# A change to a kernel

A Trainium2 kernel in Tile. Each change is traced through the code before it is run; then its result is given, and at the end why.

## The inputs

From the reference program:

~~~python
D_MODEL = 1024
BATCH = 1
SEQ = 2048
DEPTH = 1
HEAD_DIM = 64
GLA_WIDTH = 3 * D_MODEL // 8
HGRN_WIDTH = 3 * D_MODEL // 8
MLSTM_WIDTH = D_MODEL - GLA_WIDTH - HGRN_WIDTH
GLA_HEADS = GLA_WIDTH // HEAD_DIM
GLA_DK = HEAD_DIM // 2
GLA_GATE_RANK = 16
GLA_GATE_TAU = 16.0
HGRN_HEADS = HGRN_WIDTH // HEAD_DIM
HGRN_DK = HEAD_DIM
MLSTM_HEADS = MLSTM_WIDTH // HEAD_DIM
MLSTM_CONV = 4
D_FF = 4 * D_MODEL
CHUNK = 64
EPS = 1e-6
IN_SPLITS = (GLA_HEADS * GLA_DK, GLA_HEADS * GLA_DK, GLA_WIDTH, GLA_GATE_RANK, GLA_WIDTH,
             HGRN_HEADS * HGRN_DK, HGRN_HEADS * HGRN_DK, HGRN_WIDTH, HGRN_WIDTH,
             2 * MLSTM_WIDTH, MLSTM_WIDTH, MLSTM_HEADS, MLSTM_HEADS, MLSTM_WIDTH)
D_IN = sum(IN_SPLITS)
IN_OFFSETS = tuple(int(o) for o in np.cumsum(IN_SPLITS)[:-1])
kernel_name = 'hybrid_gla_hgrn2_mlstm_adaln_trunk'
_first_inputs = setup_inputs
_narrow_inputs = setup_inputs
~~~

The reference program's inputs, by name, type and shape:

~~~text
x: float32 [1, 2048, 1024]
c: float32 [1, 1024]
w_ada: float32 [1, 1024, 6144]
b_ada: float32 [1, 6144]
norm_mix: float32 [1, 1024]
norm_mlp: float32 [1, 1024]
w_in: float32 [1, 1024, 3736]
gla_w_gate: float32 [1, 16, 192]
gla_b_gate: float32 [1, 192]
gla_norm: float32 [1, 64]
hgrn_lb_logits: float32 [1, 384]
hgrn_norm: float32 [1, 64]
mlstm_conv: float32 [1, 4, 512]
mlstm_gate_b: float32 [1, 8]
mlstm_norm: float32 [1, 256]
w_out: float32 [1, 1024, 1024]
w_ff1: float32 [1, 1024, 4096]
w_ff2: float32 [1, 4096, 1024]
final_norm: float32 [1024]
~~~

## The kernel

This version passes the check below. Parts that the changes do not touch are left out, as marked.

~~~python
import numpy as np
from contextlib import ExitStack
import concourse.bass as bass
from concourse import mybir
F32 = mybir.dt.float32
F32R = mybir.dt.float32r
AF = mybir.ActivationFunctionType
ALU = mybir.AluOpType
AX = mybir.AxisListType
PSUM = bass.MemoryType.PSUM
DRAM = bass.MemoryType.DRAM
P = 128
S = 2048
D = 1024
KT = D // P
TQ = 512
NQ = S // TQ
EPS = 1e-6
NEG = -1e30
GW, HW_, MW = 384, 384, 256
OFF = {}
_o = 0
# ... lines 23 to 27 left out
D_IN = _o
GROUPS = [("f", (("hf", 0, 384),)),
# ... lines 30 to 37 left out
GN = [sum(e - b for _, b, e in g) for _, g in GROUPS]
class _K:
    pass
def _chain(gens):
    for g in gens:
        yield from g
def _layout(inp):
# ... lines 45 to 58 left out
    gains = np.concatenate([np.tile(f("gla_norm")[0], 6), np.tile(f("hgrn_norm")[0], 6),
# ... lines 60 to 78 left out
PC_C, PC_B, PC_NM, PC_NF, PC_FN, PC_G, PC_CV = 0, 8, 56, 64, 72, 80, 88
def trunk(ctx, tc, I, out, stage=9):
    nc = tc.nc
    V, A, G, T = nc.vector, nc.scalar, nc.gpsimd, nc.tensor
# ... lines 83 to 85 left out
    pool = lambda name, bufs=1, **k: ctx.enter_context(tc.tile_pool(name=name, bufs=bufs, **k))
# ... lines 87 to 90 left out
    mpx, ipx = ExitStack(), ExitStack()
    mpool = lambda name, bufs: mpx.enter_context(tc.tile_pool(name=name, bufs=bufs, side="right"))
    m1 = mpool("m1", 1)
    wp = pool("wp")
    ipool = ipx.enter_context(tc.tile_pool(name="ip", bufs=1))
    cst = cp.tile([P, 652], F32, name="cst")
# ... lines 97 to 101 left out
    pc = cp.tile([P, 104], F32, name="pc")
    dma(out=pc, in_=I["pc"])
    gateb = cp.tile([4, 2], F32, name="gateb")
    dma(out=gateb, in_=I["gateb"])
    wgate = cp.tile([17, 192], F32, name="wgate")
    dma(out=wgate, in_=I["wgate"])
    mod = cp.tile([P, 48], F32, name="mod")
    A1 = cp.tile([P, 16], F32, name="A1")
    cond = cp.tile([P, 8], F32, name="cond")
    epsb = cp.tile([P, 1], F32, name="epsb")
    V.memset(epsb, EPS)
    R = _K()
    R.zq = [dp.tile([TQ, 3, 576], F32, name=f"zq{q}") for q in range(NQ)]
    R.zv = [dp.tile([TQ, 1024], F32, name=f"zv{q}") for q in range(NQ)]
    R.zg = [dp.tile([TQ, 1024], F32, name=f"zg{q}") for q in range(NQ)]
    R.zm = [dp.tile([4, P, TQ], F32, name=f"zm{q}") for q in range(NQ)]
    gm = [cp.tile([P, 2, 128], F32, name=f"gm{i}") for i in range(NQ)]
# ... lines 119 to 121 left out
    def ahead():
        return tc.high_priority(offset=lead[0])
    def mm(ps, l, r, start, stop):
        T.matmul(out=ps, lhsT=l, rhs=r, start=start, stop=stop)
    def late():
        return tc.high_priority(offset=-LATE)
    def mm_late(ps, l, r, start, stop):
        with late():
            T.matmul(out=ps, lhsT=l, rhs=r, start=start, stop=stop)
    def tr_late(**k):
        with late():
            T.transpose(**k)
    def ln_exp(after):
        with tc.issue_after(after.ins):
            p_ = A.preload_act_table_set("natural_log_exp_and_others")
        return tc.issue_after(p_.ins)
    def split(hi, lo, src):
        A.copy(out=hi, in_=src)
        V.tensor_tensor(out=lo, in0=src, in1=hi.bitcast(F32), op=ALU.subtract)
    def weights(src, n, lp=None):
        with ahead():
            raw = wp.tile([P, 1024], F32, tag="raw", name="raw", bufs=2)
            r = raw[:, 0:n]
            dma(out=r, in_=src)
            wt = (lp or wp).tile([P, 2, 1024], F32R, tag="wt", name="wt", bufs=4 if lp else 3)
            split(wt[:, 0, 0:n], wt[:, 1, 0:n], r)
        return wt[:, :, 0:n]
    def ring():
        return wp.tile([P, 2, TQ], F32R, tag="ht", name="ht", bufs=10)
    def m5(shape=(P, TQ)):
        return wp.tile(list(shape), F32, tag="m5", name="m5", bufs=4)
    def stat(tag, bufs):
        return wp.tile([P, TQ], F32, tag=tag, name=tag, bufs=bufs)
    def modulate(hi, lo, src, rs, a_, b_):
        V.scalar_tensor_tensor(out=src, in0=src, scalar=a_, in1=rs, op0=ALU.mult, op1=ALU.mult)
        A.activation(out=hi, in_=src, func=AF.Identity, bias=b_)
        V.scalar_tensor_tensor(out=lo, in0=src, scalar=b_, in1=hi.bitcast(F32), op0=ALU.add, op1=ALU.subtract)
    def sq_acc(sm, src, first):
        if first:
            return A.activation(out=sm, in_=src, func=AF.Square)
        sq = m5()[:, 0:src.shape[-1]]
        last = A.activation(out=sq, in_=src, func=AF.Square)
        V.scalar_tensor_tensor(out=sm, in0=sm, scalar=EPS / 7 * KT, in1=sq, op0=ALU.add, op1=ALU.add)
        return last
    def newton(x, y, t, scale):
        V.tensor_scalar(out=x, in0=x, scalar1=scale, scalar2=EPS, op0=ALU.mult, op1=ALU.add)
        V.tensor_tensor(out=t, in0=y, in1=y, op=ALU.mult)
        V.scalar_tensor_tensor(out=t, in0=t, scalar=-0.5, in1=x, op0=ALU.mult, op1=ALU.mult)
        V.scalar_tensor_tensor(out=y, in0=t, scalar=1.5, in1=y, op0=ALU.add, op1=ALU.mult)
    def rstd(dst, sm, last):
        n = sm.shape[-1]
        ps = psd.tile([P, 512], F32, tag="psd", name="ps_ms")[:, 0:n]
        mm(ps, ones, sm, True, True)
        with ln_exp(last):
            A.activation(out=dst, in_=ps, func=AF.Ln, scale=1.0 / D)
            A.activation(out=dst, in_=dst, func=AF.Exp, scale=-0.5)
        V.tensor_tensor(out=sm, in0=dst, in1=dst, op=ALU.mult)
        V.scalar_tensor_tensor(out=sm, in0=ps, scalar=-0.5 / D, in1=sm, op0=ALU.mult, op1=ALU.mult)
        V.scalar_tensor_tensor(out=dst, in0=sm, scalar=1.5, in1=dst, op0=ALU.add, op1=ALU.mult)
    ada_tags, acc_tags = [], ["prod", "sdt", "alb"]
    def ada(m, o, n, slow=False):
        h, o_ = divmod(o, 512)
        kn, nt = 512 // n, n // P
        if slow:
            acc = stat("sm", 2)[:, 0:n]
        else:
            acc_tags.append(acc_tags.pop(0))
            acc = m1.tile([P, 512], F32, tag=acc_tags[-1], name="ada_acc")[:, 0:n]
        for k in range(0, KT, kn):
            if slow:
                w = m5((P, kn, n))
            else:
                ada_tags.append(ada_tags.pop(0))
                tag = ada_tags[-1]
                w = m1.tile([P, kn, n], F32, tag=tag, name="ada_w", bufs=3 if tag in ("blk", "zt") else 1)
            dma(out=w, in_=I["wada"][m, h, :, k:k + kn, o_:o_ + n])
            for j in range(k, k + kn):
                if j == 0:
                    V.tensor_scalar(out=acc, in0=w[:, 0, :], scalar1=cond[:, 0:1], scalar2=None, op0=ALU.mult)
                else:
                    V.scalar_tensor_tensor(out=acc, in0=w[:, j - k, :], scalar=cond[:, j:j + 1], in1=acc,
                                           op0=ALU.mult, op1=ALU.add)
            if slow and k % 2:
                yield
        yield
        psc = psm.tile([P, 512], F32, tag="psm", name="ps_ada")
        with tc.high_priority(offset=500):
            for j in range(nt):
                mm(psc[:, j:j + 1], acc[:, 128 * j:128 * j + 128], ones[:, 0:1], True, True)
        d = 8 * m + o // P
        V.tensor_tensor(out=mod[:, d:d + nt], in0=psc[:, 0:nt], in1=pc[:, PC_B + d:PC_B + d + nt], op=ALU.add)
        if m in (1, 4):
            oa, on = (o // P, PC_NM + o // P) if m == 1 else (8 + o // P, PC_NF + o // P)
            V.scalar_tensor_tensor(out=A1[:, oa:oa + nt], in0=mod[:, d:d + nt], scalar=1.0,
                                   in1=pc[:, on:on + nt], op0=ALU.add, op1=ALU.mult)
# ... lines 217 to 219 left out
    R.sd = [dp.tile([TQ, 576], F32, name=f"sd{q}") for q in range(NQ)]
    R.al = [dp.tile([4, 4, 128], F32, name=f"al{q}") for q in range(NQ)]
    R.zx = [dp.tile([P, KT, TQ], F32, name=f"zx{q}") for q in range(NQ)]
    SH = m1.tile([P, 3, 128], F32, name="SH")
    SG3 = m1.tile([P, 256], F32, name="SG3")
    SG4 = m1.tile([P, 128], F32, name="SG4")
    SC = m1.tile([P, 2, 130], F32, name="SC")
    zero = m1.tile([P, 384], F32R, name="zero")
    vaug = m1.tile([P, 4, 65], F32, name="vaug")
    mcar = m1.tile([4, 1], F32, name="mcar")
    Sd = m1.tile([P, 784], F32, name="Sd")
    for t_ in (SH, SG3, SG4, SC, mcar, Sd):
        G.memset(t_, 0.0)
    G.memset(vaug, 1.0)
    A.activation(out=zero, in_=cst[:, 0:384], func=AF.Copy, scale=0.0)
    def block_pass(q, s):
        o0, w0 = ((48 * s, 96), (48 * s, 96), (384, 48))[s]
        t = []
        for i in range(3):
            t.append(m1.tile([P, 16, 48], F32, tag="blk", name="blk", bufs=3))
            src = R.zq[q][:, i, o0:o0 + 4 * w0].rearrange("(b t) (g c) -> g b t c", t=16, c=w0)[:, :, :, 0:48]
            dma_m(out=t[i], in_=src)
        prod = m1.tile([P, 16, 48], F32, tag="prod", name="prod")
        sdt = Sd
        s49 = sdt.rearrange("p (j x) -> p j x", x=49)
        yield
        for d in range(16):
            n = 16 - d
            if d:
                V.tensor_tensor(out=t[1][:, 0:n, :], in0=t[1][:, 0:n, :], in1=t[2][:, d:16, :], op=ALU.mult)
            V.tensor_tensor(out=prod[:, 0:n, :], in0=t[1][:, 0:n, :], in1=t[0][:, d:16, :], op=ALU.mult)
            V.tensor_reduce(out=s49[:, 0:n, d:d + 33:16],
                            in_=prod[:, 0:n, :].rearrange("p j (u c) -> p j u c", c=16),
                            op=ALU.add, axis=AX.X)
            yield 0.15 * n + 0.2
        s48 = sdt[:, 0:768].rearrange("p (j x) -> p j x", x=48)
        for g in range(4):
            o = (6 * g + 3 * s) * 16 if s < 2 else 384 + 48 * g
            dma_m(out=R.sd[q][:, o:o + 48].rearrange("(b j) x -> b j x", j=16), in_=s48[32 * g:32 * g + 32])
        yield
    def gates(q):
        g = gm[q]
        li, y = g[:, 0, :], g[:, 1, :]
        w = lambda n, c=128: m1.tile([P, c], F32, tag="g_" + n, name="g_" + n)
        al, mt, b, be, lf, sm = w("al"), w("mt", 129), w("b"), w("be"), w("lf"), w("sm", 6)
        last = A.activation(out=al, in_=y, func=AF.Abs)
        V.tensor_scalar(out=lf, in0=y, scalar1=0.0, scalar2=None, op0=ALU.min)
        with ln_exp(last):
            A.activation(out=al, in_=al, func=AF.Exp, scale=-1.0)
            last = A.activation(out=al, in_=al, func=AF.Ln, bias=1.0)
        V.tensor_tensor(out=lf, in0=lf, in1=al, op=ALU.subtract)
        V.tensor_tensor_scan(out=b, data0=ones, data1=lf, initial=0.0, op0=ALU.mult, op1=ALU.add)
        V.memset(mt, 0.0)
        for n in range(4):
            r = slice(32 * n, 32 * n + 4)
            V.tensor_copy(out=mt[r, 0:1], in_=mcar if n == 0 else mt[32 * n - 32:32 * n - 28, 128:129])
            V.tensor_tensor_scan(out=mt[r, 1:129], data0=lf[r, :], data1=li[r, :], initial=mt[r, 0:1],
                                 op0=ALU.add, op1=ALU.max)
        V.tensor_copy(out=mcar, in_=mt[96:100, 128:129])
        yield
        V.tensor_tensor(out=al, in0=b, in1=mt[:, 1:129], op=ALU.subtract)
        V.tensor_tensor(out=be, in0=li, in1=b, op=ALU.subtract)
        for n in range(4):
            dma_m(out=R.al[q][n], in_=al[32 * n:32 * n + 4, :])
        ps = psm.tile([P, 512], F32, tag="psm", name="ps_g")
        tr = lambda i, t: tr_late(out=ps[:, 128 * i:128 * i + 128], in_=t, identity=ident)
        tr(0, be)
        V.tensor_tensor(out=sm[:, 0:1], in0=b[:, 127:128], in1=mt[:, 128:129], op=ALU.subtract)
        V.tensor_tensor(out=sm[:, 1:2], in0=sm[:, 0:1], in1=mt[:, 0:1], op=ALU.add)
        with ln_exp(last):
            A.activation(out=al, in_=al, func=AF.Exp, bias=mt[:, 0:1])
            A.activation(out=b, in_=mt[:, 1:129], func=AF.Exp, scale=-1.0)
            A.activation(out=lf, in_=be, func=AF.Exp, bias=sm[:, 0:1])
            A.activation(out=sm[:, 1:2], in_=sm[:, 1:2], func=AF.Exp)
        V.tensor_scalar(out=lf, in0=lf, scalar1=0.125, scalar2=None, op0=ALU.mult)
        V.tensor_scalar(out=sm[:, 2:6], in0=cst[:, 648:652], scalar1=sm[:, 1:2], scalar2=None, op0=ALU.mult)
        yield
        for i, t in ((1, al), (2, b), (3, lf)):
            tr(i, t)
        gT = m1.tile([P, 4, 4, 4], F32, tag="gT", name="gT", bufs=2)
        V.tensor_copy(out=gT, in_=ps.rearrange("p (i n x) -> p i n x", i=4, n=4)[:, :, :, 0:4])
        ps = psm.tile([P, 512], F32, tag="psm", name="ps_sc")
        for pr in range(2):
            mm_late(ps[:, 4 * pr:4 * pr + 4], cst[:, 392 + 128 * pr:520 + 128 * pr], sm[:, 2:6], True, True)
        sc = m1.tile([P, 2, 4], F32, tag="sc", name="sc", bufs=2)
        V.tensor_copy(out=sc, in_=ps[:, 0:8].rearrange("p (a c) -> p a c", a=2))
        R.gT, R.sc = gT, sc
        yield
    rows = lambda n: slice(128 * n, 128 * n + 128)
    def load_zt(q, n, L):
        L.zt = []
        for i in range(3):
            t = m1.tile([P, 576], F32, tag="zt", name="zt", bufs=3)
            dma_m(out=t, in_=R.zq[q][rows(n), i])
            L.zt.append(t)
    def load_v(q, n, L):
        L.v = m1.tile([P, 1024], F32, tag="v", name="v")
        dma_m(out=L.v, in_=R.zv[q][rows(n)])
    def load_qk(q, n, L):
        L.qk = m1.tile([P, 4, 128], F32, tag="mqk", name="mqk_t")
        dma_m(out=L.qk, in_=R.zm[q].rearrange("c p t -> p c t")[:, :, rows(n)])
    def load_al(q, n, L):
        L.al = m1.tile([P, 4, 128], F32, tag="alb", name="alb")
        dma_m(out=L.al, in_=R.al[q][n][None].to_broadcast([P, 4, 128]))
    def load_sd(q, n, L):
        L.sd = m1.tile([P, 576], F32, tag="sdt", name="sdt")
        dma_m(out=L.sd, in_=R.sd[q][rows(n)])
    def load_g(q, n, L):
        L.g = m1.tile([P, 1024], F32, tag="gate", name="gate")
        dma_m(out=L.g, in_=R.zg[q][rows(n)])
    def chunk(q, n, L, N):
        nxt = (lambda f: f(q, n + 1, N)) if N else (lambda f: None)
        pt = lambda nm: psm.tile([P, 512], F32, tag="psm", name=nm)
        X = m1.tile([P, 15, 128], F32, tag="X", name="X")
# ... lines 334 to 342 left out
        Q, K, F = X[:, 0:5, :], X[:, 5:10, :], X[:, 10:15, :]
        Tt = m1.tile([P, 640], F32, tag="Tt", name="Tt")
# ... lines 345 to 364 left out
        Q128 = m1.tile([P, 5, 128], F32, tag="Q128", name="Q128")
        K128 = m1.tile([P, 5, 128], F32, tag="K128", name="K128")
        t16 = Tl.rearrange("p (n h) -> p n h", h=2)
        Qv, Kv, Q32v = bl(Q, 16), bl(K, 16), bl(Q32, 16)
        K16 = m1.tile([P, 20, 16], F32, tag="K16", name="K16")
        K64 = m1.tile([P, 5, 64], F32, tag="K64", name="K64")
        Q64 = m1.tile([P, 5, 64], F32, tag="Q64", name="Q64")
# ... lines 372 to 394 left out
        last = A.copy(out=Q128[:, :, 0:32], in_=Q32[:, :, 0:32])
# ... lines 396 to 418 left out
        kw = m1.tile([P, 4, 64], F32, tag="sq", name="kw")
# ... lines 420 to 422 left out
        dsum = m1.tile([P, 12, 16], F32, tag="dsum", name="dsum")
# ... lines 424 to 427 left out
        td = m1.tile([P, 12, 8, 16], F32, tag="tm", name="td")
# ... lines 429 to 434 left out
        hi_ = m1.tile([P, 4, 65], F32, tag="hi_", name="hi_")
# ... lines 436 to 453 left out
        st = m1.tile([P, 56], F32, tag="st40", name="st40")
        den, mu, ss, rs = st[:, 0:4], st[:, 4:8], st[:, 8:24], st[:, 24:40]
# ... lines 456 to 464 left out
        sq = m1.tile([P, 6, 64], F32, tag="sq", name="sq")
# ... lines 466 to 471 left out
        for hs in ((0, 2, 4), (1, 3, 5), (6,), (7,), (8, 10), (9, 11)):
# ... lines 473 to 494 left out
        ku = m1.tile([P, 640], F32, tag="ku", name="ku")
# ... lines 496 to 514 left out
        sq = m1.tile([P, 6, 64], F32, tag="sq", name="sq")
# ... lines 516 to 536 left out
        sq = m1.tile([P, 6, 64], F32, tag="sq", name="sq")
        last = A.activation(out=sq, in_=pog[:, 0:384].rearrange("p (h c) -> p h c", c=64), func=AF.Square)
# ... lines 539 to 546 left out
    def chunk_out(q, n, L):
        pt = lambda nm: psm.tile([P, 512], F32, tag="psm", name=nm)
        poh, pog, h_, rs = L.parts
        hv = lambda t, o, k: t[:, o:o + 64 * k].rearrange("p (h c) -> p h c", c=64)
        mx = m1.tile([P, 1024], F32, tag="tm", name="mx")
# ... lines 552 to 573 left out
    def both(a, b):
        its = [a, b]
        while its:
            for g in list(its):
                try:
                    yield next(g)
                except StopIteration:
                    its.remove(g)
    def mix(q):
        Ls = [_K() for _ in range(4)]
        for f in (load_zt, load_qk, load_v):
            f(q, 0, Ls[0])
        yield from gates(q)
        load_al(q, 0, Ls[0])
        load_sd(q, 0, Ls[0])
        tail = iter(())
        for n in range(4):
            yield from both(chunk(q, n, Ls[n], Ls[n + 1] if n < 3 else None), tail)
            tail = chunk_out(q, n, Ls[n])
        yield from tail
    PASSES = ((0, 0), (0, 1), (1, 0))
    hist = cp.tile([P, 4, 3], F32, name="hist")
    V.memset(hist, 0.0)
    lb = ipool.tile([P, 2, 384], F32, name="lb")
    glT = ipool.tile([17, TQ], F32, name="glT")
    V.memset(glT, 1.0)
    def lower_bound():
        lbw = cp.tile([P, 4, 3], F32, name="lbw")
        lbd = dp.tile([2, 384], F32, name="lbd")
        dma_m(out=lbw[:, 0, :], in_=I["lbr"].rearrange("o (p j) -> (o p) j", p=P))
        V.tensor_tensor(out=lbw[:, 1, :], in0=lbw[:, 0, :], in1=lbw[:, 0, :], op=ALU.subtract)
        A.activation(out=lbw[:, 1, :], in_=lbw[:, 1, :], func=AF.Exp)
        V.reciprocal(out=lbw[:, 2, :], in_=lbw[:, 1, :])
        V.tensor_tensor(out=lbw[:, 0, :], in0=lbw[:, 1, :], in1=lbw[:, 2, :], op=ALU.mult)
        V.tensor_tensor(out=lbw[:, 2, :], in0=lbw[:, 0, :], in1=lbw[:, 0, :], op=ALU.subtract)
        V.tensor_scalar(out=lbw[:, 3, :], in0=lbw[:, 2, :], scalar1=-1.0, scalar2=1.0, op0=ALU.mult, op1=ALU.add)
        dma_m(out=lbd.rearrange("a (p j) -> p a j", p=P), in_=lbw[:, 2:4, :])
        dma_m(out=lb, in_=lbd[None].to_broadcast([P, 2, 384]))
    def load_x(q, k):
        xk = m5()
        dma(out=xk, in_=I["xq"][q, k])
        return xk
    def h_stats(xs):
        sm = stat("sm", 2)
        for k in range(KT):
            last = sq_acc(sm, xs(k), k == 0)
        rs = stat("rs", 1)
        rstd(rs, sm, last)
        return rs
    def h_k(k, xk, rs):
        ht = ring()
        modulate(ht[:, 0], ht[:, 1], xk, rs, A1[:, k:k + 1], mod[:, k:k + 1])
        return ht
    def inproj(q, hts, nxt):
        zq, zv, zg = R.zq[q], R.zv[q], R.zg[q]
        st_ = lambda n, tag="st", bufs=3: ipool.tile([P, n], F32, tag=tag, name=tag, bufs=bufs)
        def silu(out, src):
            A.activation(out=out, in_=src, func=AF.Sigmoid)
            V.tensor_tensor(out=out, in0=src, in1=out, op=ALU.mult)
        def conv(ct, src):
            raw = st_(515, "cvr", 2)
            V.tensor_copy(out=raw[:, 0:3], in_=hist[:, ct, :])
            A.copy(out=raw[:, 3:515], in_=src)
            V.tensor_copy(out=hist[:, ct, :], in_=raw[:, 512:515])
            y = st_(512)
            cw = lambda t: pc[:, PC_CV + 4 * ct + t:PC_CV + 4 * ct + t + 1]
            A.activation(out=y, in_=raw[:, 0:512], func=AF.Copy, scale=cw(0))
            for t in range(1, 4):
                V.scalar_tensor_tensor(out=y, in0=raw[:, t:t + 512], scalar=cw(t), in1=y,
                                       op0=ALU.mult, op1=ALU.add)
            A.activation(out=raw[:, 0:512], in_=y, func=AF.Sigmoid)
            V.tensor_tensor(out=y, in0=y, in1=raw[:, 0:512], op=ALU.mult)
            dma_s(out=R.zm[q][ct], in_=y)
        def evac(kind, ti, ps, n):
            r = slice(128 * ti, 128 * ti + 128)
            if kind == "conv":
                return conv(ti, ps)
            s_ = st_(n)
            if kind == "f":
# ... lines 653 to 657 left out
                V.tensor_tensor(out=k_, in0=k_, in1=lb[:, 1, :], op=ALU.mult)
                dma_s(out=zq[r, 2, 0:384], in_=s_)
                dma_s(out=zq[r, 1, 0:384], in_=k_)
            elif kind == "q":
                silu(s_[:, 0:384], ps[:, 24:408])
                V.tensor_copy(out=s_[:, 384:408], in_=ps[:, 0:24])
                gate_in(q, ti, s_[:, 384:408])
                dma_s(out=zq[r, 0, 0:384], in_=s_[:, 0:384])
            elif kind == "gqk":
                A.activation(out=s_[:, 0:192], in_=ps[:, 0:192], func=AF.Copy, scale=float(32 ** -0.5))
                A.copy(out=s_[:, 192:384], in_=ps[:, 192:384])
                dma_s(out=zq[r, 0:2, 384:576], in_=s_.rearrange("p (a c) -> p a c", a=2))
            elif kind == "m":
                A.activation(out=s_[:, 0:256], in_=ps[:, 0:256], func=AF.Sigmoid)
# ... lines 672 to 674 left out
            elif kind in ("hi", "gv"):
                A.copy(out=s_, in_=ps[:, 0:n])
                o = 384 if kind == "hi" else 0
                dma_s(out=zv[r, o:o + n], in_=s_)
            else:
                if kind == "hout":
                    A.activation(out=s_, in_=ps[:, 0:n], func=AF.Sigmoid)
                else:
                    silu(s_, ps[:, 0:n])
                o = 384 if kind == "hout" else 0
                dma_s(out=zg[r, o:o + n], in_=s_)
        def part(g, c0, n, ps, kk):
            kind = GROUPS[g][0]
            w = weights(I[f"wg{g}"][:, 2 * kk:2 * kk + 2, c0:c0 + n], 2 * n).rearrange("p a (k n) -> p a k n", k=2)
            for ti in range(len(ps)):
                for k2 in range(2):
                    k = 2 * kk + k2
                    t = slice(128 * ti, 128 * ti + 128)
                    for i, (a, b) in enumerate(PASSES):
                        first, fin = k == 0 and i == 0, k == KT - 1 and i == 2
                        if kind == "conv":
                            mm(ps[ti], w[:, b, k2, t], hts[k][:, a, :], first, fin)
                        else:
                            mm(ps[ti][:, :n], hts[k][:, a, t], w[:, b, k2, :], first, fin)
                if kk == 3:
                    with ahead():
                        evac(kind, ti + c0 // 128, ps[ti], n)
                if q:
                    pump(6 * n / 2400)
        banks = lambda n, pl=psd, tag="psd": [pl.tile([P, 512], F32, tag=tag, name="ps_ip") for _ in range(n)]
        work = [[(g, 0, GN[g], 4, psd, "psd")] for g in range(len(GROUPS))]
        if q == 0:
            work[0].append((2, 0, 384, 3, psm, "psm"))
            work[2] = [(2, 384, 128, 1, psd, "psd")]
        for g, items in enumerate(work):
            last = g == len(GROUPS) - 1 and q < NQ - 1
            if last:
                rs = nxt.pop()
            pss = [banks(nb, pl, tag) for _, _, _, nb, pl, tag in items]
            for kk in range(4):
                if last and kk == 1:
                    nxt.extend([h_k(k, load_x(q + 1, k), rs) for k in range(2)])
                for it, ps in zip(items, pss):
                    part(it[0], it[1], it[2], ps, kk)
                if g == 3 and kk == 0 and q < NQ - 1:
                    nxt.append(h_stats(lambda k: load_x(q + 1, k)))
                yield
            if GROUPS[g][0] == "q":
                gla_gate(q)
        if last:
            nxt.extend([h_k(k, load_x(q + 1, k), rs) for k in range(2, KT)])
    def gate_in(q, ti, sm):
        r = slice(32 * ti, 32 * ti + 4)
        ps = psm.tile([P, 512], F32, tag="psm", name="ps_gt")
        T.transpose(out=ps[0:16, 0:128], in_=sm[:, 0:16], identity=ident)
        T.transpose(out=ps[0:4, 128:256], in_=sm[:, 16:20], identity=ident)
        T.transpose(out=ps[0:4, 256:384], in_=sm[:, 20:24], identity=ident)
        A.copy(out=glT[0:16, 128 * ti:128 * ti + 128], in_=ps[0:16, 0:128])
        for i in range(2):
            V.tensor_scalar(out=gm[q][r, i, :], in0=ps[0:4, 128 + 128 * i:256 + 128 * i],
                            scalar1=gateb[:, i:i + 1], scalar2=None, op0=ALU.add)
    def gla_gate(q):
        ga = [ipool.tile([P, 2, 192], F32, tag="st", name="ga", bufs=3) for _ in range(2)]
        gn = [ipool.tile([P, 2, 192], F32, tag="cvr", name="gn", bufs=2) for _ in range(2)]
        for tp in range(2):
            ps = psm.tile([P, 512], F32, tag="psm", name="ps_gl")
            for ti in range(2):
                t = 2 * tp + ti
                mm(ps[:, 192 * ti:192 * ti + 192], glT[:, 128 * t:128 * t + 128], wgate, True, True)
            pv = ps[:, 0:384].rearrange("p (a c) -> p a c", a=2)
            last = A.activation(out=ga[tp], in_=pv, func=AF.Abs)
            V.tensor_scalar(out=gn[tp], in0=pv, scalar1=0.0, scalar2=None, op0=ALU.min)
        with ln_exp(last):
            for tp in range(2):
                A.activation(out=ga[tp], in_=ga[tp], func=AF.Exp, scale=-1.0)
            for tp in range(2):
                A.activation(out=ga[tp], in_=ga[tp], func=AF.Ln, bias=1.0)
                V.tensor_tensor(out=gn[tp], in0=gn[tp], in1=ga[tp], op=ALU.subtract)
            for tp in range(2):
                A.activation(out=gn[tp], in_=gn[tp], func=AF.Exp, scale=1.0 / 16)
                dma_s(out=R.zq[q][256 * tp:256 * tp + 256, 2, 384:576].rearrange("(a p) c -> p a c", p=P), in_=gn[tp])
    R.x1 = [dp.tile([P, KT, TQ], F32, name=f"x1{q}") for q in range(NQ)]
    def outproj_in(q):
        mt = []
        for c in range(KT):
            raw = m5()
            dma_m(out=raw, in_=R.zx[q][:, c, :])
            mt.append(ring())
            split(mt[c][:, 0], mt[c][:, 1], raw)
        return mt
    def outproj(q, mt):
        sm = stat("sm", 2)
        for dt in range(KT):
            xr = load_x(q, dt)
            w = weights(I["wo"][dt].rearrange("p c n -> p (c n)"), 1024)
            ps = psd.tile([P, 512], F32, tag="psd", name="ps_op")
            for c in range(KT):
                for i, (a, b) in enumerate(PASSES):
                    mm(ps, w[:, b, 128 * c:128 * c + 128], mt[c][:, a], c == 0 and i == 0, c == KT - 1 and i == 2)
                if c % 2:
                    pump(1.3)
            with ahead():
                V.scalar_tensor_tensor(out=xr, in0=ps, scalar=mod[:, 16 + dt:17 + dt], in1=xr,
                                       op0=ALU.mult, op1=ALU.add)
                last = sq_acc(sm, xr, dt == 0)
                dma(out=R.x1[q][:, dt, :], in_=xr)
        return sm, last
    def ffn_in(q, sm, last):
        rs = stat("rs", 1)
        rstd(rs, sm, last)
        h2 = []
        for k in range(KT):
            t = m5()
            dma_m(out=t, in_=R.x1[q][:, k, :])
            h2.append(ring())
            modulate(h2[k][:, 0], h2[k][:, 1], t, rs, A1[:, 8 + k:9 + k], mod[:, 24 + k:25 + k])
        return h2
    def f1(fp, h2, ft):
        w = weights(I["w1"][ft].rearrange("p c n -> p (c n)"), 1024)
        hd = fp.tile([P, 2, TQ], F32R, tag="hd", name="hd", bufs=5)
        ps = psd.tile([P, 512], F32, tag="psd", name="ps_f1")
        for k in range(KT):
            for i, (a, b) in enumerate(PASSES):
                mm(ps, w[:, b, 128 * k:128 * k + 128], h2[k][:, a], k == 0 and i == 0, k == KT - 1 and i == 2)
            if k % 2:
                pump(1.3)
        with ahead():
            r = m5()
            A.activation(out=r, in_=ps, func=AF.Relu)
            A.activation(out=hd[:, 0], in_=r, func=AF.Square)
            A.activation(out=r, in_=r, func=AF.Square)
            V.tensor_tensor(out=hd[:, 1], in0=r, in1=hd[:, 0].bitcast(F32), op=ALU.subtract)
        return hd
    def w2_parts(b, dp_, lp=None):
        return weights(I["w2"][b, dp_].rearrange("p d f n -> p (d f n)"), 1024, lp)
    def f2_tile(hds, b, acc, w, dt, c):
        n = c.stop - c.start
        ps = psd.tile([P, 512], F32, tag="psd", name="ps_f2")[:, 0:n]
        for f in range(4):
            for i, (a, k) in enumerate(PASSES):
                o = 512 * (dt % 2) + 128 * f
                mm(ps, w[:, k, o:o + 128], hds[f][:, a, c], f == 0 and i == 0, f == 3 and i == 2)
            if f % 2 and b < 7:
                pump(1.3)
        with ahead():
            V.scalar_tensor_tensor(out=acc[:, dt, c], in0=ps, scalar=mod[:, 40 + dt:41 + dt],
                                   in1=acc[:, dt, c], op0=ALU.mult, op1=ALU.add)
    ALL = slice(0, TQ)
    def f2(fp, hds, b, acc, hook=None):
        for dp_ in range(4):
            w = w2_parts(b, dp_)
            for dt in (2 * dp_, 2 * dp_ + 1):
                f2_tile(hds, b, acc, w, dt, ALL)
                if hook and dt == 0:
                    hook()
    def final(q, acc, rs, c=ALL, nd=4):
        for dt in range(KT):
            V.scalar_tensor_tensor(out=acc[:, dt, c], in0=acc[:, dt, c],
                                   scalar=pc[:, PC_FN + dt:PC_FN + dt + 1], in1=rs,
                                   op0=ALU.mult, op1=ALU.mult)
            if dt % nd == nd - 1:
                dma(out=out[q, :, dt - nd + 1:dt + 1, c], in_=acc[:, dt - nd + 1:dt + 1, c])
    def f2_last(lp, hds, acc):
        ws = [w2_parts(7, dp_, lp) for dp_ in range(4)]
        cs = [slice(256 * h, 256 * h + 256) for h in range(2)]
        sm, rs = ([lp.tile([P, 256], F32, name=f"{n}{h}") for h in range(2)] for n in ("sm", "rs"))
        last = [None, None]
        for h in range(2):
            for dt in range(KT):
                f2_tile(hds, 7, acc, ws[dt // 2], dt, cs[h])
                sq = sq_acc(sm[h], acc[:, dt, cs[h]], dt == 0)
                if dt < KT - 1:
                    last[h] = sq
                if h == 1 and dt == 1:
                    rstd(rs[0], sm[0], last[0])
                    final(NQ - 1, acc, rs[0], cs[0])
        rstd(rs[1], sm[1], last[1])
        final(NQ - 1, acc, rs[1], cs[1], 2)
    prog = _K()
    prog.ready, prog.blocks, prog.mixed, prog.nb, prog.nm = 0, 0, 0, 0, 0
    def all_blocks():
        for q in range(NQ):
            for s_ in range(3):
                for c in block_pass(q, s_):
                    prog.nb += 1
                    yield c
            prog.blocks = q + 1
    def all_mixes():
        for q in range(NQ):
            for c in mix(q):
                prog.nm += 1
                yield c
            prog.mixed = q + 1
    bg_, mg = all_blocks(), all_mixes()
    credit = [0.0]
    NB, NM = 54, 107
    CB, CM = 75.6, 85.6
    DUE = (448, 802, 1176, 1550)
    prog.us = prog.spent = 0.0
    def step():
        can_b = prog.blocks < prog.ready
        can_m = prog.mixed < prog.blocks
        if can_b and can_m:
            can_m = prog.nb / NB - 1 - prog.mixed >= (prog.nm / NM - prog.mixed) * RUN
        g = mg if can_m else bg_ if can_b else None
        if g is None:
            return 1e9
        c = next(g, None)
        return 0.8 if c is None else c
    def pump(us):
        prog.us += us
        need = [(CB * min(q + 1 + RUN, NQ) + CM * (q + 1) - prog.spent) / max(DUE[q] - SLACK[q] - prog.us, 8.0)
                for q in range(prog.mixed, NQ)]
        credit[0] = min(credit[0] + us * min(max(need, default=0.0), 1.0), 8.0)
        while credit[0] > 0:
            c = step()
            if c > 1e6:
                credit[0] = 0.0
            else:
                credit[0] -= c
                prog.spent += c
    def finish(q):
        while prog.mixed <= q:
            prog.spent += step()
    xs = []
    for tag, n in (("X", 3), ("tm", 3), ("v", 2)):
        t = m1.tile([P, n, TQ], F32, tag=tag, name="x0")
        for i in range(n):
            dma(out=t[:, i, :], in_=I["xq"][0, len(xs)])
            xs.append(t[:, i, :])
    rs = h_stats(lambda k: xs[k])
    lower_bound()
    hts = []
    ada_tags[:] = ["blk", "zt", "mqk", "Q128", "K128", "ku", "Tt", "gate"] + ["blk", "zt"] * 2
    def start(o, n):
        g1, g0 = ada(1, o, n), ada(0, o, n)
        next(g1)
        next(g0)
        next(g1)
        next(g0)
    start(0, 256)
    bg = [ada(m, o, 512, True) for m in (2, 4, 3, 5) for o in (0, 512)]
    bg = _chain(bg)
    for q in range(NQ):
        nxt = []
        it = inproj(q, hts, nxt)
        n = 0
        while True:
            if q == 0 and n < 4:
                hts += [h_k(k, xs[k], rs) for k in (2 * n, 2 * n + 1)]
            if q == 0 and n >= 16 and n % BG[0] == 0 or q and n % BG[1] == 0 and n < 34:
                next(bg, None)
            if next(it, it) is it:
                break
            if q == 0 and n < 3:
                start(256 * n + 256, 256)
            elif n == 3:
                lead[0] = AHEAD
            n += 1
        if q == NQ - 2:
            for _ in bg:
                pass
        hts = nxt
        prog.ready = q + 1
        if stage == 1:
            return R
    ipx.close()
    fp = ctx.enter_context(tc.tile_pool(name="fp", bufs=1))
    finish(0)
    sm = outproj(0, outproj_in(0))
    h2 = ffn_in(0, *sm)
    hds = []
    for q in range(NQ):
        acc = fp.tile([P, KT, TQ], F32, tag="acc", name="acc")
        for k in range(0, KT, 4):
            dma_m(out=acc[:, k:k + 4, :], in_=R.x1[q][:, k:k + 4, :])
        hds += [f1(fp, h2, ft) for ft in range(len(hds), 4)]
        for b in range(7):
            nh = [f1(fp, h2, 4 * b + 4)]
            f2(fp, hds, b, acc)
            nh += [f1(fp, h2, 4 * b + 4 + i) for i in range(1, 4)]
            hds = nh
        nx = []
        hook = None
        if q < NQ - 1:
            finish(q + 1)
            sm1 = outproj(q + 1, outproj_in(q + 1))
            hook = lambda: nx.append(ffn_in(q + 1, *sm1))
        if q == NQ - 1:
            f2_last(lp, hds, acc)
            break
        f2(fp, hds, 7, acc, hook)
        h2 = nx[0]
        hds = [f1(fp, h2, ft) for ft in range(FQ)]
        sm = stat("sm", 2)
        for dt in range(KT):
            last = sq_acc(sm, acc[:, dt, :], dt == 0)
        rs = stat("rs", 1)
        rstd(rs, sm, last)
        final(q, acc, rs)
        if q == NQ - 2:
            mpx.close()
            lp = ctx.enter_context(tc.tile_pool(name="lp", bufs=1, side="right"))
    return R
SLACK = (20, 60, 60, 60)
AHEAD = 60
LATE = 20
RUN = 0.2
BG = (4, 2)
FQ = 2
_OUT_SHAPE = (4, P, KT, TQ)
def kernel(**inputs):
    import concourse.bacc as _bacc
    import concourse.tile as _tile
    from concourse.bass_utils import run_bass_kernel_spmd as _run
    nc = _bacc.Bacc("TRN2", target_bir_lowering=False, num_devices=1)
    arrays = _layout(inputs)
    I = {n: nc.dram_tensor(n, a.shape, mybir.dt.from_np(a.dtype), kind="ExternalInput").ap()
         for n, a in arrays.items()}
    out = nc.dram_tensor("out", _OUT_SHAPE, F32, kind="ExternalOutput").ap()
    with _tile.TileContext(nc) as tc:
        with ExitStack() as ctx:
            trunk(ctx, tc, I, out)
    r = _run(nc, [arrays], core_ids=[0])
    o = r.results[0]["out"]
    return np.ascontiguousarray(o.transpose(0, 3, 2, 1).reshape(1, S, D))
~~~

## The check

Each version is built for the chip and then run in the instruction-level simulator with its race detector on. The run must end, and the outputs must be finite and agree with the reference within bounds. A version can fail by a data race, a semaphore race, a deadlock, NaN or inf, wrong values, a read of memory that it has not written, or a refusal by the build. The simulator fills memory that was never written with NaN and refuses most reads of bytes that still belong to an earlier tile. Tile gives a tile its slot at its first write; tiles of one tag take their slots in the order in which the code first writes them, while other ready work may be reordered; a deadlock over slots is found when the kernel is built. The race detector takes semaphore waits and drains, with what follows from them, as order. Queue order serves between TensorE's matmuls and transposes, except in the row-tile case below; on another engine it does not order a compute instruction's write after an earlier compute instruction's read, whatever the distance. It also counts as data races, when nothing orders them, two engines on one PSUM bank and 32-partition quadrant, reads included; two matmuls from different row tiles of one tiling mode into one bank and quadrant; and two Pool instructions in which different Q7 cores both read or both write the same 16 partitions, the cores being counted from each operand's start partition. A wait on an engine's compute instruction covers its earlier compute instructions. Most reads of SBUF or PSUM bytes last written under another tensor's name are refused, padding included.

## Change 1, to the kernel above

~~~diff
--- before.py
+++ after.py
@@ -156,10 +156,10 @@
         V.scalar_tensor_tensor(out=src, in0=src, scalar=a_, in1=rs, op0=ALU.mult, op1=ALU.mult)
         A.activation(out=hi, in_=src, func=AF.Identity, bias=b_)
         V.scalar_tensor_tensor(out=lo, in0=src, scalar=b_, in1=hi.bitcast(F32), op0=ALU.add, op1=ALU.subtract)
-    def sq_acc(sm, src, first):
+    def sq_acc(sm, src, first, over=False):
         if first:
             return A.activation(out=sm, in_=src, func=AF.Square)
-        sq = m5()[:, 0:src.shape[-1]]
+        sq = src if over else m5()[:, 0:src.shape[-1]]
         last = A.activation(out=sq, in_=src, func=AF.Square)
         V.scalar_tensor_tensor(out=sm, in0=sm, scalar=EPS / 7 * KT, in1=sq, op0=ALU.add, op1=ALU.add)
         return last
@@ -233,16 +233,18 @@
     G.memset(vaug, 1.0)
     A.activation(out=zero, in_=cst[:, 0:384], func=AF.Copy, scale=0.0)
     def block_pass(q, s):
-        o0, w0 = ((48 * s, 96), (48 * s, 96), (384, 48))[s]
+        c0 = (lambda g: 96 * g + 48 * s) if s < 2 else (lambda g: 384 + 48 * g)
         t = []
         for i in range(3):
             t.append(m1.tile([P, 16, 48], F32, tag="blk", name="blk", bufs=3))
-            src = R.zq[q][:, i, o0:o0 + 4 * w0].rearrange("(b t) (g c) -> g b t c", t=16, c=w0)[:, :, :, 0:48]
-            dma_m(out=t[i], in_=src)
+            for g in range(4):
+                src = R.zq[q][:, i, c0(g):c0(g) + 48].rearrange("(b t) c -> b t c", t=16)
+                dma_m(out=t[i][32 * g:32 * g + 32], in_=src)
         prod = m1.tile([P, 16, 48], F32, tag="prod", name="prod")
         sdt = Sd
         s49 = sdt.rearrange("p (j x) -> p j x", x=49)
-        yield
+        prog.loaded = prog.us + LOAD
+        yield 0.0
         for d in range(16):
             n = 16 - d
             if d:
@@ -620,6 +622,17 @@
         rs = stat("rs", 1)
         rstd(rs, sm, last)
         return rs
+    def h_stats_slow(q, res):
+        sm = stat("sm", 2)
+        x = []
+        for k in range(0, KT + 2, 2):
+            x += [load_x(q, i) for i in range(k, min(k + 2, KT))]
+            for i in range(max(k - 2, 0), k):
+                last = sq_acc(sm, x[i], i == 0, True)
+            yield
+        rs = stat("rs", 1)
+        rstd(rs, sm, last)
+        res.append(rs)
     def h_k(k, xk, rs):
         ht = ring()
         modulate(ht[:, 0], ht[:, 1], xk, rs, A1[:, k:k + 1], mod[:, k:k + 1])
@@ -702,6 +715,7 @@
                 if q:
                     pump(6 * n / 2400)
         banks = lambda n, pl=psd, tag="psd": [pl.tile([P, 512], F32, tag=tag, name="ps_ip") for _ in range(n)]
+        hs = None
         work = [[(g, 0, GN[g], 4, psd, "psd")] for g in range(len(GROUPS))]
         if q == 0:
             work[0].append((2, 0, 384, 3, psm, "psm"))
@@ -716,8 +730,10 @@
                     nxt.extend([h_k(k, load_x(q + 1, k), rs) for k in range(2)])
                 for it, ps in zip(items, pss):
                     part(it[0], it[1], it[2], ps, kk)
-                if g == 3 and kk == 0 and q < NQ - 1:
-                    nxt.append(h_stats(lambda k: load_x(q + 1, k)))
+                if 4 * g + kk == STATS and q < NQ - 1:
+                    hs = h_stats_slow(q + 1, nxt)
+                if hs:
+                    next(hs, None)
                 yield
             if GROUPS[g][0] == "q":
                 gla_gate(q)
@@ -754,18 +770,39 @@
                 A.activation(out=gn[tp], in_=gn[tp], func=AF.Exp, scale=1.0 / 16)
                 dma_s(out=R.zq[q][256 * tp:256 * tp + 256, 2, 384:576].rearrange("(a p) c -> p a c", p=P), in_=gn[tp])
     R.x1 = [dp.tile([P, KT, TQ], F32, name=f"x1{q}") for q in range(NQ)]
-    def outproj_in(q):
+    def spare(spec, src):
+        ts = []
+        for tag, n, bufs in spec:
+            t = m1.tile([P, n, TQ], F32, tag=tag, name="spare", bufs=bufs)
+            ts += [t[:, i, :] for i in range(n)]
+        for k, t in enumerate(ts):
+            dma_m(out=t, in_=src(k))
+        return ts
+    SPARE_Z = (("X", 3, 1), ("tm", 3, 1), ("v", 2, 1))
+    SPARE_X = (("gate", 2, 1), ("Q128", 1, 1), ("K128", 1, 1), ("ku", 1, 1), ("zt", 1, 3), ("zt", 1, 3), ("zt", 1, 3))
+    def outproj_in(q, lp=None):
         mt = []
+        if lp is None:
+            raws = spare(SPARE_Z, lambda c: R.zx[q][:, c, :])
         for c in range(KT):
-            raw = m5()
-            dma_m(out=raw, in_=R.zx[q][:, c, :])
-            mt.append(ring())
+            if lp is None:
+                raw = raws[c]
+            else:
+                raw = lp.tile([P, TQ], F32, tag="raw", name="raw", bufs=4)
+                dma_m(out=raw, in_=R.zx[q][:, c, :])
+            if lp is None:
+                mt.append(ring())
+            else:
+                if c % 2 == 0:
+                    two = lp.tile([P, 2, 1024], F32R, tag="wt", name="mt", bufs=4)
+                mt.append(two[:, c % 2].rearrange("p (a t) -> p a t", a=2))
             split(mt[c][:, 0], mt[c][:, 1], raw)
         return mt
-    def outproj(q, mt):
+    def outproj(q, mt, lp=None):
         sm = stat("sm", 2)
+        xs = spare(SPARE_X, lambda k: I["xq"][q, k]) if lp is None else None
         for dt in range(KT):
-            xr = load_x(q, dt)
+            xr = xs[dt] if xs else load_x(q, dt)
             w = weights(I["wo"][dt].rearrange("p c n -> p (c n)"), 1024)
             ps = psd.tile([P, 512], F32, tag="psd", name="ps_op")
             for c in range(KT):
@@ -778,15 +815,18 @@
                                        op0=ALU.mult, op1=ALU.add)
                 last = sq_acc(sm, xr, dt == 0)
                 dma(out=R.x1[q][:, dt, :], in_=xr)
-        return sm, last
-    def ffn_in(q, sm, last):
+        return xs, sm, last
+    def ffn_in(q, xs, sm, last, lp=None):
         rs = stat("rs", 1)
         rstd(rs, sm, last)
         h2 = []
         for k in range(KT):
-            t = m5()
-            dma_m(out=t, in_=R.x1[q][:, k, :])
-            h2.append(ring())
+            if xs:
+                t = xs[k]
+            else:
+                t = lp.tile([P, TQ], F32, tag="raw", name="raw", bufs=4)
+                dma_m(out=t, in_=R.x1[q][:, k, :])
+            h2.append(ring() if lp is None else lp.tile([P, 2, TQ], F32R, name=f"h2_{k}"))
             modulate(h2[k][:, 0], h2[k][:, 1], t, rs, A1[:, 8 + k:9 + k], mod[:, 24 + k:25 + k])
         return h2
     def f1(fp, h2, ft):
@@ -827,13 +867,24 @@
                 f2_tile(hds, b, acc, w, dt, ALL)
                 if hook and dt == 0:
                     hook()
-    def final(q, acc, rs, c=ALL, nd=4):
+    def final(q, acc, rs, c=ALL, nd=2):
         for dt in range(KT):
             V.scalar_tensor_tensor(out=acc[:, dt, c], in0=acc[:, dt, c],
                                    scalar=pc[:, PC_FN + dt:PC_FN + dt + 1], in1=rs,
                                    op0=ALU.mult, op1=ALU.mult)
             if dt % nd == nd - 1:
                 dma(out=out[q, :, dt - nd + 1:dt + 1, c], in_=acc[:, dt - nd + 1:dt + 1, c])
+    def final_steps(q, acc):
+        sm = stat("sm", 2)
+        for dt in range(KT):
+            last = sq_acc(sm, acc[:, dt, :], dt == 0)
+            if dt % 4 == 3:
+                yield
+        rs = stat("rs", 1)
+        rstd(rs, sm, last)
+        yield
+        final(q, acc, rs)
+        yield
     def f2_last(lp, hds, acc):
         ws = [w2_parts(7, dp_, lp) for dp_ in range(4)]
         cs = [slice(256 * h, 256 * h + 256) for h in range(2)]
@@ -868,11 +919,11 @@
     bg_, mg = all_blocks(), all_mixes()
     credit = [0.0]
     NB, NM = 54, 107
-    CB, CM = 75.6, 85.6
-    DUE = (448, 802, 1176, 1550)
-    prog.us = prog.spent = 0.0
+    CB, CM = 73.2, 85.6
+    DUE = (448, 802, 1176, LAST)
+    prog.us = prog.spent = prog.loaded = 0.0
     def step():
-        can_b = prog.blocks < prog.ready
+        can_b = prog.blocks < prog.ready and prog.us >= prog.loaded
         can_m = prog.mixed < prog.blocks
         if can_b and can_m:
             can_m = prog.nb / NB - 1 - prog.mixed >= (prog.nm / NM - prog.mixed) * RUN
@@ -895,7 +946,11 @@
                 prog.spent += c
     def finish(q):
         while prog.mixed <= q:
-            prog.spent += step()
+            c = step()
+            if c > 1e6:
+                prog.loaded = prog.us
+            else:
+                prog.spent += c
     xs = []
     for tag, n in (("X", 3), ("tm", 3), ("v", 2)):
         t = m1.tile([P, n, TQ], F32, tag=tag, name="x0")
@@ -943,45 +998,49 @@
     finish(0)
     sm = outproj(0, outproj_in(0))
     h2 = ffn_in(0, *sm)
-    hds = []
+    acc = fp.tile([P, KT, TQ], F32, name="acc")
+    tail = iter(())
     for q in range(NQ):
-        acc = fp.tile([P, KT, TQ], F32, tag="acc", name="acc")
-        for k in range(0, KT, 4):
-            dma_m(out=acc[:, k:k + 4, :], in_=R.x1[q][:, k:k + 4, :])
-        hds += [f1(fp, h2, ft) for ft in range(len(hds), 4)]
+        hds = []
+        for ft in range(4):
+            hds.append(f1(fp, h2, ft))
+            next(tail, None)
+        for k in range(0, KT, 2):
+            dma_m(out=acc[:, k:k + 2, :], in_=R.x1[q][:, k:k + 2, :])
         for b in range(7):
             nh = [f1(fp, h2, 4 * b + 4)]
+            if q == NQ - 2 and b == EARLY + 1:
+                h2n = ffn_in(NQ - 1, *sm1, lp)
             f2(fp, hds, b, acc)
             nh += [f1(fp, h2, 4 * b + 4 + i) for i in range(1, 4)]
             hds = nh
-        nx = []
+            if q == NQ - 2 and b == EARLY:
+                finish(NQ - 1)
+                mpx.close()
+                lp = ctx.enter_context(tc.tile_pool(name="lp", bufs=1, side="right"))
+                sm1 = outproj(NQ - 1, outproj_in(NQ - 1, lp), lp)
         hook = None
-        if q < NQ - 1:
-            finish(q + 1)
-            sm1 = outproj(q + 1, outproj_in(q + 1))
-            hook = lambda: nx.append(ffn_in(q + 1, *sm1))
         if q == NQ - 1:
             f2_last(lp, hds, acc)
             break
+        if q < NQ - 2:
+            finish(q + 1)
+            sm1 = outproj(q + 1, outproj_in(q + 1))
+            nx = []
+            hook = lambda: nx.append(ffn_in(q + 1, *sm1))
         f2(fp, hds, 7, acc, hook)
-        h2 = nx[0]
-        hds = [f1(fp, h2, ft) for ft in range(FQ)]
-        sm = stat("sm", 2)
-        for dt in range(KT):
-            last = sq_acc(sm, acc[:, dt, :], dt == 0)
-        rs = stat("rs", 1)
-        rstd(rs, sm, last)
-        final(q, acc, rs)
-        if q == NQ - 2:
-            mpx.close()
-            lp = ctx.enter_context(tc.tile_pool(name="lp", bufs=1, side="right"))
+        h2 = nx[0] if hook else h2n
+        tail = final_steps(q, acc)
     return R
 SLACK = (20, 60, 60, 60)
 AHEAD = 60
+EARLY = 5
+LAST = 1480
+STATS = 14
+LOAD = 10.0
 LATE = 20
 RUN = 0.2
 BG = (4, 2)
-FQ = 2
 _OUT_SHAPE = (4, P, KT, TQ)
 def kernel(**inputs):
     import concourse.bacc as _bacc
~~~

### Trace

1. The diff in order:
 - `sq_acc` gains `over`, which squares into `src` in place of an `m5` tile.
 - `block_pass` loads each `blk` tile by four DMAs of 32 partitions, sets `prog.loaded` and yields 0.0.
 - `h_stats_slow` is a new generator (tags `m5`, `sm`, `rs`, `psd`), started at `4 * g + kk == STATS`.
 - `spare`, `SPARE_Z` and `SPARE_X` borrow m1 tags `X`, `tm`, `v`, `gate`, `Q128`, `K128`, `ku`, `zt`.
 - `outproj_in`, `outproj` and `ffn_in` use them, or `lp` tiles.
 - `final` stores pairs; `final_steps` is a generator.
 - `step` and `finish` handle `prog.loaded`.
 - The main loop keeps one `acc`, moves `finish(3)` to `b == EARLY`, and opens `lp` there.

2. `over=True`: is a square read later as x? `h_stats_slow` squares its own `load_x` tile, and `h_k` gets a new `load_x(q + 1, k)`. The in-place ScalarE square is followed by the VectorE add that reads it, a dependency that Tile tracks. At k=0 two loads; at k=2 two more and squares of 0, 1; at k=8 squares of 6, 7. Four `m5` slots hold the four live tiles, and the squares free them without any later code. Closed.

3. `h_stats_slow` timing: six trips are needed, five with a yield and one that appends `rs`. They start at count 14 and end at 19. The last group pops `rs` at its start. Lines 30 to 37 of GROUPS are partly left out, but the passing code appended at g == 3 (count 12) and popped in the last group. `inproj` and the printed group count leave count 19 before the last group if there are at least six groups; kinds f, q, gqk, m, hi, gv, conv, hout and the gate kind are printed, so there are more. Closed.

4. `block_pass` addresses. For s=0, g=3: c0 = 288, columns 288 to 335; old: o0=0, w0=96, g=3 gives 288. For s=2, g=3: 384+144=528 to 575, inside 576. Partition 32g+b holds block b of 512/16 = 32. Same data as before. The closure reads `prog`, which is assigned before the first `next`. Closed.

5. `step` may return 1e9 when blocks are not loaded. `pump` zeroes the credit; `finish` sets `prog.loaded = prog.us`, so the next `can_b` is true. The Python loop ends. Closed.

6. Shapes in `spare`. `X` takes 3*512 = 1536 of 1920 floats, `tm` 1536 of 1536, `v` 1024 of 1024, `gate` 1024, `Q128`, `K128`, `ku` 512 of 640 each, `zt` 512 of 576 with bufs 3. No slot grows. Eight tiles result from each list. Closed for space.

7. Who holds these slots when `spare` is called? `finish(0)` runs until `prog.mixed` is 1. That assignment stands after `for c in mix(q)` in `all_mixes`, so it is reached only inside a `next(mg)` that goes on to the first yield of `mix(1)`. Before that yield `mix(1)` runs `for f in (load_zt, load_qk, load_v): f(q, 0, Ls[0])`, then the first part of `gates`. So the DMA writes of the chunk (1, 0) tiles `zt` (three) and `v` (one slot, `bufs` 1) are in the code before `outproj(0, outproj_in(0))`. If pumping had gone further into `gates(1)`, these tiles would still be live.

8. `outproj_in(0)` then calls `spare(SPARE_Z, ...)`. Its `v` tile is written after `L.v` of chunk (1, 0) in code order, so it takes the one slot only once every reader of that `L.v` is done. Those readers are in `chunk(1, 0)`, emitted later, by the `pump` calls of `outproj` or after. Does something in that chunk wait for `outproj` in turn?

9. `outproj(0)` opens with `xs = spare(SPARE_X, ...)`, before any of its pumps. That puts spare tiles first in line for `gate`, `Q128`, `K128` and `ku`, one slot each. They are read by the residual update and `dma(out=R.x1...)`, and last by `modulate` in `ffn_in(0, xs, sm, last)`, because `t = xs[k]`. `modulate` needs `rs`, from `rstd(rs, sm, last)`, where `sm` sums all eight `xr`, each from a `ps` over `mt[0]` to `mt[7]`.

10. `mt[6]` and `mt[7]` are split from `raws[6]` and `raws[7]`, which are the two halves of the spare `v` tile. So: spare `v` waits for the last reads of chunk (1, 0)'s `L.v`; the spare `Q128`, `K128`, `ku` slots wait for `ffn_in(0)`, which waits for `mt[6]`; and `chunk(1, 0)` writes its own `Q128` at `last = A.copy(out=Q128[:, :, 0:32], ...)` and its `ku` only after those are free.

11. Does a read of `L.v` follow from `Q128`, `K128` or `ku`? The loop `for hs in ((0, 2, 4), ...)` after `Q128` and `K128`, and the state product after `ku`, are left out. The value rows of a chunk must multiply scores made from the query and key tiles, and the state update must multiply the keys by the values; `L.v` is the only printed load of values. Those readers then stand behind `Q128`, `K128` and `ku`. The cycle is: spare `v` → `L.v` release → chunk products → `Q128`/`ku` slot → `ffn_in` → `outproj` matmuls → `mt[6]` → spare `v`.

12. Can reordering break it? No: each edge is a data dependence or the order of first writes in a one-slot tag, which reordering keeps. In the old code `raw` and `xr` came from `m5`, which chunks do not use, so no such edge was there.

13. `zt`: three spares wait for chunk (1, 0)'s `L.zt`, which can be read early when `X` is built; by itself this need not close a cycle. `X` and `tm` of `SPARE_Z` are freed by `split`.

14. The `lp` path: `finish(3)` exhausts `mg`, no next mix starts, `mpx.close()` follows. `final_steps` does its last store and scaling before the `acc` reload in code order (four `next` calls, four yields). Nothing further.

15. Weighed: the space, index and generator changes close. The slot cycle at the first `outproj` stands on every schedule, with only the unseen readers of `v` as doubt. The forecast is a deadlock over slots found at build time.

Verdict before the run: it deadlocks (chance of passing: 17 in 100).

### Result

The version deadlocked.

~~~text
DeadlockException: Deadlock detected!
Tile alb_9171 (needed by I-9172, InstDMACopy from kernel.py::325) is waiting for a slot of tag 'alb' (without tag= or offset=, a tile's tag is its name) of pool 'm1' (bufs=1); all of that tag's slots are held by alb_8886.
Tile spare_7963 (needed by I-7970, InstDMACopy from kernel.py::779) is waiting for a slot of tag 'v' of pool 'm1' (bufs=1); all of that tag's slots are held by v_7577.
Tile wt_8129 (needed by I-8130, InstTensorCopy from kernel.py::139) is waiting for a slot of tag 'wt' (without tag= or offset=, a tile's tag is its name) of pool 'wp' (bufs=3); all of that tag's slots are held by wt_8014, wt_8050, wt_8088.
Tile raw_8206 (needed by I-8207, InstDMACopy from kernel.py::145) is waiting for a slot of tag 'raw' (without tag= or offset=, a tile's tag is its name) of pool 'wp' (bufs=2); all of that tag's slots are held by raw_8127, raw_8165.
Tile gate_9054 (needed by I-9055, InstDMACopy from kernel.py::331) is waiting for a slot of tag 'gate' (without tag= or offset=, a tile's tag is its name) of pool 'm1' (bufs=1); all of that tag's slots are held by spare_7997.
Tile g_al_15892 (needed by I-15898, InstActivation from kernel.py::267) is waiting for a slot of tag 'g_al' (without tag= or offset=, a tile's tag is its name) of pool 'm1' (bufs=1); all of that tag's slots are held by g_al_11607.
Tile zt_9048 (needed by I-9049, InstDMACopy from kernel.py::315) is waiting for a slot of tag 'zt' (without tag= or offset=, a tile's tag is its name) of pool 'm1' (bufs=3); all of that tag's slots are held by spare_8001, spare_8002, spare_8003.
Tile sdt_10509 (needed by I-10510, InstDMACopy from kernel.py::328) is waiting for a slot of tag 'sdt' (without tag= or offset=, a tile's tag is its name) of pool 'm1' (bufs=1); all of that tag's slots are held by sdt_9851.
[cut]
~~~

## Trying a fix

Steps 7 to 12 found it: `spare_7963` waits for the `v` slot of `v_7577`, while `spare_7997` holds `gate` and `spare_8001` to `spare_8003` hold `zt`. The repair can keep `mix(q + 1)` unstarted when `prog.mixed` is set, hence a yield in `all_mixes`. The message is cut.

~~~diff
--- before.py
+++ after.py
@@ -917,4 +917,5 @@
                 yield c
             prog.mixed = q + 1
+            yield 0.0
     bg_, mg = all_blocks(), all_mixes()
     credit = [0.0]
~~~

The next mix now starts only once its blocks are finished. Starting mix 1 needs 2 * 73.2 + 85.6 = 232 units, against about 200 spent near 448; mix 2 needs 390.8 against about 360, mix 3 549.6 against about 510. So `spare` comes first and later chunks wait for `ffn_in`, with no edge back. Risks are a pacing estimate that is off, and the `lp` path, whose slots the first deadlock may have hidden. Chance of passing: 83 in 100.

The patched version passed the check.

The run confirms that ending the `next` before the following mix's loads removes the deadlock, and that the `lp` path fits; it was not run on a chip. The added `yield 0.0` cures the fault and gives up the early loads of the next mix. The pacing figures are estimates that the run did not print: nothing else stops `pump` from starting that mix before `spare`, so a change to `SLACK` or `RUN` needs them recounted.

## Why change 1 failed

Tiles of one tag are first written in code order, as the check states. A borrowed tile that waits for an earlier holder is therefore safe only if that holder can be released without a slot whose own release waits, through other work, for the borrowed tile. Needing a borrowed slot that is freed independently, as the `X` slot is by `split`, closes no cycle. Before the change `raw` and `xr` came from `m5`, which chunks do not use, so the early loads of the next mix did no harm. Which borrowed tag the readers of `v` wait behind is not shown, since those lines of `chunk` are left out.

On a chip. The build stops while the instructions are being ordered, so no program exists and nothing reaches a chip.

The trace in hindsight. The forecast was right. Steps 7 to 11 decided it. The message settles the `v` edge, and the pass of the patched version, which changes only when the next mix starts, bears out step 7. Step 3 rested on the group count, whose lines are left out, and step 11 on the unseen chunk lines that read `v`; the stall supports step 11 without naming the reader. Step 13 set `zt` aside for the tiles of chunk (1, 0); the message shows later `zt` loads blocked by the spares as well.

To carry over. When a change lends the slots of a pipeline's tags to another phase, find how far the generator has already run when the borrowing starts. Then ask whether a tile that it has already placed can be released only by work that must wait for the borrowed tiles, and whether those are released only after the borrower gets that tile's slot.
